# A change to a kernel

A Trainium2 kernel in raw Bass. Each change is traced through the code before it is run; then its result is given, and at the end why.

## The inputs

From the reference program:

~~~python
D_MODEL = 1024
BATCH = 1
SEQ = 512
DEPTH = 2
N_EVEN = (DEPTH + 1) // 2
N_ODD = DEPTH // 2
NORM_EPS = 1e-6
SSD_HEAD_DIM = 64
SSD_HEADS = 16
SSD_GROUPS = 2
SSD_HEADS_PER_GROUP = SSD_HEADS // SSD_GROUPS
SSD_STATE = 128
SSD_CHUNK = 128
CONV_WIDTH = 4
D_SSM = SSD_HEADS * SSD_HEAD_DIM
CONV_DIM = D_SSM + 2 * SSD_GROUPS * SSD_STATE
GLA_HEADS = 4
GLA_KEY_DIM = D_MODEL // 2
GLA_VAL_DIM = D_MODEL
GLA_HEAD_K = GLA_KEY_DIM // GLA_HEADS
GLA_HEAD_V = GLA_VAL_DIM // GLA_HEADS
GLA_GATE_RANK = 16
GLA_GATE_NORM = 16.0
GLA_CHUNK = 64
IN_SIZES = (D_SSM, CONV_DIM, SSD_HEADS, GLA_KEY_DIM, GLA_KEY_DIM, GLA_VAL_DIM, GLA_VAL_DIM, GLA_GATE_RANK)
IN_COLS = sum(IN_SIZES)
MIX_WIDTH = D_SSM + GLA_VAL_DIM
MLA_HEADS = 16
MLA_NOPE = 64
MLA_ROPE = 32
MLA_V = 64
MLA_Q_RANK = 384
MLA_KV_RANK = 256
ROPE_THETA = 10000.0
ATTN_BLOCK = 128
FFN_HIDDEN = -(-(8 * D_MODEL) // (3 * 256)) * 256
DEPTH_2 = 1
HG_HEADS = 8
HG_DK = 128
HG_DV = 128
HG_CHUNK = 64
RET_HEADS = 4
def setup_inputs(seed=0):
    out = dict(first_inputs(seed))
    for name, value in second_inputs(seed + 1).items():
        if name != "x":
            out[name + "_2"] = value
    return out
def setup_inputs(seed=0):
    import zlib
    import numpy as np
    out = dict(_drawn_inputs(seed))
    spreads = {}
    factors = {'ssd_norm': 2.933,
     'gla_norm': 3.985,
     'mix_norm_odd': 5.926,
     'q_lora_norm': 8.0,
     'kv_lora_norm': 6.973,
     'q_nope_norm': 8.0,
     'q_rope_norm': 8.0,
     'k_nope_norm': 8.0,
     'k_rope_norm': 8.0,
     'norm_mix_w_2': 3.226,
     'hg_norm_w_2': 24.043,
     'norm_ffn_w_2': 27.424,
     'final_norm_w_2': 7.752}
    for name, (base, spread) in spreads.items():
        noise = np.random.default_rng([zlib.crc32(name.encode()), seed]).standard_normal(out[name].shape)
        drawn = base * np.exp(spread * noise) if base else spread * noise
        out[name] = jnp.asarray(drawn.astype(out[name].dtype))
    for name, factor in factors.items():
        out[name] = (out[name] * factor).astype(out[name].dtype)
    return out
~~~

## The kernel

This version passes the check below. Parts that the changes do not touch are left out, as marked.

~~~python
import math
from contextlib import ExitStack, nullcontext
import numpy as np
import concourse.bass as bass
from concourse import mybir
F32 = mybir.dt.float32
F32R = mybir.dt.float32r
I32 = mybir.dt.int32
U32 = mybir.dt.uint32
ALU = mybir.AluOpType
ACT = mybir.ActivationFunctionType
AX = mybir.AxisListType
P = 128
T = 512
# ... lines 15 to 26 left out
        self.sem = ctx.enter_context(nc.semaphore(name))
        self.base = 0
    def at(self, n):
        return self.base + n
# ... lines 31 to 41 left out
def const_table():
# ... lines 43 to 54 left out
    for name, top, low in (("q_sum_even", 1.5, 3.0), ("q_sum_odd", 3.0, 1.5)):
        out[name] = np.where(s[None, :] < 64, top, low).astype(f) * out["ones64"]
    keep = np.ones((P, T), f)
    keep[:, ::P] = 0.0
    out["keep"] = keep
# ... lines 60 to 64 left out
    out["mla_sin"] = np.tile(np.sin(ang), (8, 1)).astype(f)
    scale = f(96.0 ** -0.5)
    flat, cos, sin = np.full((64, T), scale, f), out["mla_cos"][0:32] * scale, out["mla_sin"][0:32] * scale
    sin = np.concatenate([-sin[0:16], sin[16:32]])
    out["q_trig_even"] = np.concatenate([flat, cos, sin]).astype(f)
    out["q_trig_odd"] = np.concatenate([cos, sin, flat]).astype(f)
# ... lines 71 to 73 left out
    out["ret_sin"] = np.sin(ang).astype(f)
# ... lines 75 to 101 left out
class Core:
    def __init__(self, nc, ctx, dram):
# ... lines 104 to 109 left out
        self.w_hi = self.sb(ctx, "w_hi", [P, PARTS], F32R)
        self.w_lo = self.sb(ctx, "w_lo", [P, PARTS], F32R)
# ... lines 112 to 119 left out
        self.ps = ctx.enter_context(nc.psum_tensor("ps", [P, 8, T], F32))
# ... lines 121 to 180 left out
        at, n = CONST_AT[name]
        return self.dram["consts"][:, at:at + n]
RS = 7
def start(c, block, x_dram, then, weight, sq):
    at = CONST_AT["ident"][0]
# ... lines 186 to 200 left out
    def _(pool):
        pool.sem_inc(c.lo_done.sem, 2)
        for s in range(2):
            piece = slice(s * SLOT, s * SLOT + D)
            pool.wait_ge(c.hi_done.sem, c.hi_done.at(s + 1))
            pool.tensor_tensor(c.w_lo[:, piece], c.ring[:, piece], c.w_hi[:, piece].bitcast(F32), ALU.subtract
# ... lines 207 to 319 left out
    at = slice(SLOT, SLOT + width)
# ... lines 321 to 323 left out
def low_second(c, pool, width):
    at = slice(SLOT, SLOT + width)
    pool.wait_ge(c.hi_done.sem, c.hi_done.at(2))
    pool.tensor_tensor(c.w_lo[:, at], c.ring[:, at], c.w_hi[:, at].bitcast(F32), ALU.subtract).then_inc(c.lo_done.sem, 1)
class Normal:
# ... lines 329 to 349 left out
    def gpsimd(self, pool):
        c = self.c
        if self.width:
            at = slice(SLOT, SLOT + self.width)
            pool.wait_ge(c.hi_done.sem, c.hi_done.at(2))
            pool.tensor_tensor(c.w_lo[:, at], c.ring[:, at], c.w_hi[:, at].bitcast(F32), ALU.subtract
# ... lines 356 to 396 left out
def start_pieces(c, block, then, more=None):
# ... lines 398 to 406 left out
    def _(pool):
        if then:
            pool.sem_inc(c.lo_done.sem, 2)
        for s, piece in enumerate(then):
            at = slice(s * SLOT, s * SLOT + piece.shape[1])
            pool.wait_ge(c.hi_done.sem, c.hi_done.at(s + 1))
            pool.tensor_tensor(c.w_lo[:, at], c.ring[:, at], c.w_hi[:, at].bitcast(F32), ALU.subtract
# ... lines 414 to 418 left out
        at = slice(s * SLOT, s * SLOT + piece.shape[1])
        arrived(act, (c.slot0_loaded, c.slot1_loaded), s, s)
        act.copy(c.w_hi[:, at], c.ring[:, at]).then_inc(c.hi_done.sem, 1)
def passes(pe, out, w_hi, w_lo, x_hi, x_lo, start, stop):
    pe.matmul(out, w_hi, x_hi, start=start, stop=False)
    pe.matmul(out, w_hi, x_lo, start=False, stop=False)
    return pe.matmul(out, w_lo, x_hi, start=False, stop=stop)
def low_last(c, pe, out, w_hi, w_lo, x_hi, x_lo, n, start, stop, low):
    for k in range(n):
        at = slice(k * P, (k + 1) * P)
# ... lines 429 to 431 left out
    for k in range(n):
        mm = pe.matmul(out, w_lo[:, k * P:(k + 1) * P], x_hi(k), start=False, stop=stop and k == n - 1)
# ... lines 434 to 443 left out
def linear_block(c, ctx, w, kt, nb, hi, lo, dst, add, src, then, beside, root_of, normal, more, extra=(), rest=0,
# ... lines 445 to 481 left out
    with opened(c, run) as block:
# ... lines 483 to 566 left out
        def _(pool):
# ... lines 568 to 575 left out
            def one(i, r, q, m, s):
                pool.wait_ge(c.hi_done.sem, c.hi_done.at(1) + m)
                pool.tensor_tensor(half(c.w_lo, s), raw(s), half(c.w_hi, s).bitcast(F32), ALU.subtract
# ... lines 579 to 596 left out
            def low_then(s):
                nw = then[s].shape[1]
                pool.wait_ge(c.hi_done.sem, c.hi_done.at(1 + s + total))
                pool.tensor_tensor(half(c.w_lo, s, nw), raw(s, nw), half(c.w_hi, s, nw).bitcast(F32), ALU.subtract
# ... lines 601 to 609 left out
        def _(pe):
            if head:
                pe.sem_inc(c.piece_free.sem, 2)
            def one(i, r, q, m, s, first=False, second=False):
# ... lines 614 to 622 left out
                if plain:
                    mm = low_last(c, pe, c.ps[:, bank0 + r, :], half(c.w_hi, s), half(c.w_lo, s), lambda k: hi(q * pt + k),
                                  lambda k: lo(q * pt + k), pt, q == 0, q == np_ - 1, c.lo_done.at(3) + m)
                for k in range(0 if plain else pt):
# ... lines 627 to 637 left out
                    mm = passes(pe, c.ps[:, bank0 + r, :], half(c.w_hi, s)[:, at], half(c.w_lo, s)[:, at],
# ... lines 639 to 717 left out
def linear_tokens(c, w, kt, nb, hi, lo, dst, beside=None, run=None, head=True):
# ... lines 719 to 737 left out
    with opened(c, run) as block:
# ... lines 739 to 757 left out
        def _(pool):
            if not loads:
                pool.sem_inc(c.lo_done.sem, 2)
            def one(i, r, q, m, s):
                at = slice(s * SLOT, s * SLOT + wd)
                pool.wait_ge(c.hi_done.sem, c.hi_done.at(1) + m)
                pool.tensor_tensor(c.w_lo[:, at], c.ring[:, s * SLOT:s * SLOT + wd], c.w_hi[:, at].bitcast(F32), ALU.subtract
# ... lines 765 to 767 left out
        def _(pe):
            if head:
                pe.sem_inc(c.piece_free.sem, 2)
            def one(i, r, q, m, s, first=False):
                pe.wait_ge(c.lo_done.sem, c.lo_done.at(3) + m)
                for t in range(NCH):
                    if q == 0 and not first:
                        pe.wait_ge(c.bank_free.sem, c.bank_free.at(1 + t) + i * NCH)
                    tt = slice(t * P, (t + 1) * P)
                    for k in range(2):
                        at = slice(s * SLOT + k * T, s * SLOT + (k + 1) * T)
                        mm = passes(pe, c.ps[:, 4 * (r ^ flip) + t, :], hi(2 * q + k)[:, tt], lo(2 * q + k)[:, tt],
                                    c.w_hi[:, at], c.w_lo[:, at], q == 0 and k == 0, q == np_ - 1 and k == 1)
# ... lines 781 to 810 left out
class Beside:
# ... lines 812 to 838 left out
    def low(self, pool, m):
        c = self.c
        pool.wait_ge(c.hi_done.sem, c.hi_done.at(1 + m))
        pool.tensor_tensor(self.slot(c.w_lo, m), self.slot(c.ring, m), self.slot(c.w_hi, m).bitcast(F32), ALU.subtract
# ... lines 843 to 848 left out
    def products(self, pe, parts):
        c = self.c
        for n in range(self.part, self.part + parts):
# ... lines 852 to 863 left out
            for j in (2 * (k - DT), 2 * (k - DT) + 1):
                mm = pe.matmul(out, self.slot(c.w_lo, m)[:, j * P:(j + 1) * P], self.hi(j), start=False, stop=j == DT - 1)
# ... lines 866 to 868 left out
    def keep(self, act, m):
        c = self.c
        act.wait_ge(c.piece_free.sem, c.piece_free.at(3 + m))
        act.copy(self.dst(m), c.ps[:, self.banks[m % 2], :]).then_inc(c.bank_free.sem, 1)
        if m + 2 < self.nb:
            self.high(act, m + 2)
# ... lines 875 to 928 left out
class StateSpace:
# ... lines 930 to 947 left out
    def rows(self, ctx):
# ... lines 949 to 953 left out
        self.keep = c.sb(ctx, "keep", [NH, T])
# ... lines 955 to 966 left out
    def sync(self, sp, m):
        c, d = self.c, self.c.dram
        if m == 0:
            sp.dma_start(self.keep[:], c.const("keep")[0:NH, :]).then_inc(self.keep_loaded.sem, 16)
# ... lines 971 to 1005 left out
    def vector(self, dve, i):
        c = self.c
        if i == 0:
# ... lines 1009 to 1019 left out
            dve.tensor_tensor_scan(self.acum[:], self.keep[:], self.a[:], 0.0, ALU.mult, ALU.add).then_inc(self.acum_made.sem, 1)
# ... lines 1021 to 1049 left out
def ssd(c, z, xbc, state, then):
# ... lines 1051 to 1054 left out
    with ExitStack() as ctx:
# ... lines 1056 to 1059 left out
        S = c.sb(ctx, "state", [P, NG, CARRY, T])
# ... lines 1061 to 1068 left out
        with nc.Block() as block:
# ... lines 1070 to 1163 left out
            def _(pool):
# ... lines 1165 to 1177 left out
                pool.tensor_tensor(c.w_lo[:, 0:D], c.ring[:, 0:D], c.w_hi[:, 0:D].bitcast(F32), ALU.subtract
# ... lines 1179 to 1259 left out
def forget_attention(c, q, k, F, v, out, roots, gate, masks, masks_loaded, fill):
# ... lines 1261 to 1263 left out
    with ExitStack() as ctx:
# ... lines 1265 to 1268 left out
        S = c.sb(ctx, "S", [P, 2, CARRY, P])
# ... lines 1270 to 1273 left out
        moved, grown, kept, base_kept = tally("moved"), tally("grown"), tally("kept"), tally("base_kept")
# ... lines 1275 to 1297 left out
        with nc.Block() as block:
# ... lines 1299 to 1302 left out
            def _(pe):
# ... lines 1304 to 1309 left out
                def scores(h, l):
# ... lines 1311 to 1315 left out
                    if l < MASKED:
                        n = level(h, l) - 1
                        if n >= 2:
                            pe.wait_ge(kept.sem, kept.at(n - 1))
# ... lines 1320 to 1391 left out
            def _(act):
# ... lines 1393 to 1415 left out
                fill.keep(act, 0)
                fill.keep(act, 1)
                fill.silu(act, 0)
                fill.keep(act, 2)
                fill.silu(act, 1)
                for a in range(0, H - 2, 2):
                    keep_turn(a)
                    keep_turn(a + 1)
                    fill.keep(act, 3 + a)
# ... lines 1425 to 1431 left out
                    if a < H - 4:
                        fill.keep(act, 4 + a)
# ... lines 1434 to 1448 left out
            def _(dve):
# ... lines 1450 to 1472 left out
                def keep(h, l):
                    n = level(h, l) - 1
                    dve.wait_ge(level_done.sem, level_done.at(n + 1))
                    if n < 4:
                        dve.wait_ge(zeroed.sem, zeroed.at(1))
                        dve.wait_ge(masks_loaded.sem, masks_loaded.at(16))
                    if l == 0 and h >= 4:
                        dve.wait_ge(summed.sem, summed.at(h - 3))
                    masked(h, l, n % 2).then_inc(kept.sem, 1)
# ... lines 1482 to 1501 left out
                for a in range(0, H, 2):
                    decay(a, 0)
                    decay(a + 1, 0)
                    for l in range(1, LV + 1):
                        for h in (a, a + 1):
                            if l <= MASKED:
                                keep(h, l - 1)
# ... lines 1509 to 1544 left out
    c.spend(H * MASKED, level_done, kept)
# ... lines 1546 to 1634 left out
def direct_attention(c, x, v, out, gate, then):
    nc = c.nc
    H, W = 4, 2 * P
    with ExitStack() as ctx:
        kendT = c.sb(ctx, "kendT", [P, 2, T])
        S = c.sb(ctx, "S", [P, 2, 3, W])
        sq = c.sb(ctx, "sq", [P, 2, T])
        tally = c.tally
        scored, kept, turned, turn_kept = tally("scored"), tally("kept"), tally("turned"), tally("turn_kept")
# ... lines 1644 to 1646 left out
        with nc.Block() as block:
# ... lines 1648 to 1653 left out
            def _(pe):
                def cut(t, j):
                    return t[:, j * P:(j + 1) * P]
                def scores(h):
                    if h >= 2:
                        pe.wait_ge(kept.sem, kept.at(2 * (h - 1)))
# ... lines 1660 to 1681 left out
                def outputs(h):
                    pe.wait_ge(kept.sem, kept.at(2 * h + 2))
# ... lines 1684 to 1750 left out
            def _(dve):
                def keep(h):
                    dve.wait_ge(scored.sem, scored.at(h + 1))
                    if h >= 2:
                        dve.wait_ge(summed.sem, summed.at(h - 1))
                    chunks = lambda t, rows: t[rows, h % 2, :].rearrange("p (j t) -> p j t", t=P)
                    up, down = slice(0, 64), slice(64, P)
                    dve.copy_predicated(chunks(x.A, up), x.later[up, :].unsqueeze(1).broadcast_to([64, NCH, P]),
                                        chunks(c.ps, up)).then_inc(kept.sem, 1)
                    dve.copy_predicated(chunks(x.A, down)[:, :, 64:P],
                                        x.later[down, 64:P].unsqueeze(1).broadcast_to([64, NCH, 64]),
                                        chunks(c.ps, down)[:, :, 64:P]).then_inc(kept.sem, 1)
# ... lines 1763 to 1775 left out
                keep(0)
                for h in range(H):
                    if h + 1 < H:
                        keep(h + 1)
# ... lines 1780 to 1782 left out
            def _(pool):
                pool.sem_inc(c.lo_done.sem, 2)
                pool.wait_ge(c.hi_done.sem, c.hi_done.at(1))
                pool.tensor_tensor(c.w_lo[:, 0:D], c.ring[:, 0:D], c.w_hi[:, 0:D].bitcast(F32), ALU.subtract
# ... lines 1787 to 1793 left out
    c.spend(2 * H, kept, o_free, o_squared, gated)
    c.spend(CARRY * H, s_summed, s_made)
    c.started = (2, 1)
class GatedGates:
    def __init__(self, c, ctx, small, B):
        self.c, self.small, self.B = c, small, B
        self.keep = c.sb(ctx, "keep", [P, T])
# ... lines 1801 to 1807 left out
        self.loads = [(self.w2[32:48, :], c.dram["gla_gk_w2"], self.w2_loaded),
                      (self.keep[:], c.const("keep"), self.keep_loaded)]
# ... lines 1810 to 1832 left out
    def vector(self, dve, i):
        c, low = self.c, self.low
        if 4 <= i < 8:
# ... lines 1836 to 1846 left out
            dve.tensor_tensor_scan(self.B[:, k, :], self.keep[:], low[:, k, :], 0.0, ALU.mult, ALU.add
# ... lines 1848 to 1934 left out
def swiglu(c, layer, then, x_in, run, weight, ahead):
# ... lines 1936 to 1941 left out
    with ExitStack() as ctx:
        hid_hi = c.sb(ctx, f"hid_hi{layer}", [P, HT, T], F32R)
        hid_lo = c.sb(ctx, f"hid_lo{layer}", [P, HT, T], F32R)
        with ExitStack() as inner:
# ... lines 1946 to 1948 left out
            with nullcontext(run) as block:
# ... lines 1950 to 1990 left out
                def _(pool):
                    def low(p, m):
                            u, at = m % 2, slice((2 * (m % 2) + m // 2) * D, (2 * (m % 2) + m // 2 + 1) * D)
                            pool.wait_ge(c.hi_done.sem, c.hi_done.at(1 + m) + p * 4)
                            pool.tensor_tensor(c.w_lo[:, at], c.ring[:, u * SLOT:u * SLOT + D], c.w_hi[:, at].bitcast(F32),
# ... lines 1996 to 2006 left out
                    pool.tensor_tensor(c.w_lo[:, 0:DW], c.ring[:, 0:DW], c.w_hi[:, 0:DW].bitcast(F32), ALU.subtract
                                       ).then_inc(c.lo_done.sem, 1)
                @block.tensor
                def _(pe):
                    def tile(m, k):
                        w0 = (2 * (m % 2) + m // 2) * D
                        at = slice(w0 + k * P, w0 + (k + 1) * P)
                        return passes(pe, c.ps[:, (m + 2) % 4, :], c.w_hi[:, at], c.w_lo[:, at], hh(k), hl(k), k == 0, k == DT - 1)
                    def piece(p, m):
# ... lines 2016 to 2018 left out
                        mm = low_last(c, pe, c.ps[:, (m + 2) % 4, :], c.w_hi[:, w0], c.w_lo[:, w0], hh, hl, DT, True, True,
# ... lines 2020 to 2078 left out
def latent_attention(c, then, q, oq, x_in, run):
# ... lines 2080 to 2087 left out
    with ExitStack() as ctx:
        tally = c.tally
        mats_loaded, trig_loaded = tally("mats_loaded"), tally("trig_loaded")
        made, kept, tiles_read = tally("made"), tally("kept"), tally("tiles_read")
        lat_squared, lat_summed, lat_log, lat_rs = (
            tally("lat_squared"), tally("lat_summed"), tally("lat_log"), tally("lat_rs"))
        lat_normed, lat_high, lat_split = tally("lat_normed"), tally("lat_high"), tally("lat_split")
        rope_swapped, rope_turned, rope_made, rope_copied = (
            tally("rope_swapped"), tally("rope_turned"), tally("rope_made"), tally("rope_copied"))
        k_squared, k_summed, k_log, k_rs, k_normed = (
            tally("k_squared"), tally("k_summed"), tally("k_log"), tally("k_rs"), tally("k_normed"))
        q_squared, q_summed, q_log, q_rs, q_normed = (
            tally("q_squared"), tally("q_summed"), tally("q_log"), tally("q_rs"), tally("q_normed"))
        scored, masked, max_made, exp_done = tally("scored"), tally("masked"), tally("max_made"), tally("exp_done")
        turned, turn_kept, weighed = tally("turned"), tally("turn_kept"), tally("weighed")
        inverted, o_kept, o_turned, o_high, o_low = (
            tally("inverted"), tally("o_kept"), tally("o_turned"), tally("o_high"), tally("o_low"))
        key = c.sb(ctx, "k_heads", [P, HEADS, T])
        v = c.sb(ctx, "v", [P, NCH, D])
        trigs = c.sb(ctx, "q_trig", [P, 2, T])
        spare = c.sb(ctx, "spare", [P, T])
        mats = c.sb(ctx, "mats", [P, len(MATS), P])
        nm = c.sb(ctx, "neg_max", [P, 4])
        sm = c.sb(ctx, "row_sum", [P, 8])
        mat = {name: mats[:, m, :] for m, name in enumerate(MATS)}
        lat = v[:].rearrange("p j (a t) -> p (j a) t", t=T)
        kv_hi, kv_lo = c.h_hi[:, 3:5, :], c.h_lo[:, 3:5, :]
        cos, sin, rot = lat[:, 6, :], lat[:, 7, :], q[:, 7, :]
        tail = c.ring[:, PARTS - T:PARTS]
        q_sq = [lat[:, k, :] for k in (0, 1, 3, 4, 5, 7)] + [tail, spare[:]]
        probs = [c.ring[:, at:at + T] for at in (2 * T, 3 * T, SLOT + 2 * T)]
        turns = [tail, spare[:]]
        heads_out = [trigs[:, s, :].rearrange("p (i n) -> p i n", i=NCH) for s in range(2)]
        def kept_at(x):
            return kept.at(x + 1 if x < 6 else 2 * x - 4 if x < 14 else x + 9)
        def split_at(p):
            return c.lo_done.at(3 + p)
        with nullcontext(run) as block:
            @block.sync
            def _(sp):
                at = CONST_AT[MATS[0]][0]
                sp.wait_ge(c.bank_free.sem, c.bank_free.at(2))
                sp.wait_ge(c.squares_added.sem, c.squares_added.at(DT - 1))
                sp.dma_start(mats[:].rearrange("p m n -> p (m n)"), d["consts"][:, at:at + len(MATS) * P]
                             ).then_inc(mats_loaded.sem, 16)
                for p in range(2, np_):
                    if p == 4:
                        for dst, name in ((cos, "mla_cos"), (sin, "mla_sin"), (trigs[:, 0, :], TRIG[0]), (trigs[:, 1, :], TRIG[1])):
                            sp.dma_start(dst, c.const(name)).then_inc(trig_loaded.sem, 16)
                    s = p % 2
                    sp.wait_ge(c.lo_done.sem, split_at(p - 2))
                    sp.dma_start(c.ring[:, s * SLOT:s * SLOT + pieces[p].shape[1]], pieces[p]).then_inc(loaded[s].sem, 16)
                for s, piece in enumerate(then):
                    sp.wait_ge(c.lo_done.sem, split_at(np_ - 1))
                    sp.dma_start(c.ring[:, s * SLOT:s * SLOT + piece.shape[1]], piece).then_inc(loaded[s].sem, 16)
            @block.gpsimd
            def _(pool):
                def low(p):
                    at = slice(p % 2 * SLOT, p % 2 * SLOT + pieces[p].shape[1])
                    pool.wait_ge(c.hi_done.sem, c.hi_done.at(p + 1))
                    pool.tensor_tensor(c.w_lo[:, at], c.ring[:, at], c.w_hi[:, at].bitcast(F32), ALU.subtract
                                       ).then_inc(c.lo_done.sem, 1)
                x_in.last_added(pool)
                low_second(c, pool, 2 * D)
                for p in range(2, 6):
                    low(p)
                pool.wait_ge(rope_made.sem, rope_made.at(1))
# ... lines 2155 to 2163 left out
                for s, piece in enumerate(then):
                    at = slice(s * SLOT, s * SLOT + piece.shape[1])
                    pool.wait_ge(c.hi_done.sem, c.hi_done.at(np_ + s + 1))
                    pool.tensor_tensor(c.w_lo[:, at], c.ring[:, at], c.w_hi[:, at].bitcast(F32), ALU.subtract
                                       ).then_inc(c.lo_done.sem, 1)
            @block.tensor
            def _(pe):
                def latent(x):
                    if x % 2 == 0:
                        pe.wait_ge(c.lo_done.sem, split_at(x // 2))
                    if x >= 2:
                        pe.wait_ge(kept.sem, kept_at(x - 2))
                    w0 = x // 2 % 2 * SLOT + x % 2 * D
                    for k in (3, 4, 0, 1, 2, 5, 6, 7):
                        at = slice(w0 + k * P, w0 + (k + 1) * P)
                        mm = passes(pe, c.ps[:, x % 2, :], c.w_hi[:, at], c.w_lo[:, at], hh(k), hl(k), k == 3, k == 7)
# ... lines 2180 to 2187 left out
                def keys(i):
# ... lines 2189 to 2191 left out
                    if i < 2 or i >= 4:
                        pe.wait_ge(kept.sem, kept_at(4 + i if i < 2 else 2 + i))
                    for k in range(2):
                        at = slice(SLOT + (2 * i + k) * P, SLOT + (2 * i + k + 1) * P)
                        mm = passes(pe, c.ps[:, i % 4, :], c.w_hi[:, at], c.w_lo[:, at], kv_hi[:, k, :], kv_lo[:, k, :],
                                    k == 0, k == 1)
                    mm.then_inc(made.sem, 1)
                def key_sum(i):
                    if i == 0:
                        pe.wait_ge(lat_normed.sem, lat_normed.at(6))
                    if i == 3:
                        pe.wait_ge(rope_turned.sem, rope_turned.at(1))
                    if i >= 4:
                        pe.wait_ge(k_normed.sem, k_normed.at(2 * (i - 3)))
                    pe.wait_ge(k_squared.sem, k_squared.at(i + 1))
                    pe.matmul(c.ps[:, 4 + i % 4, :], mat["ones64"], q[:, 8 + i, :], start=True, stop=True
                              ).then_inc(k_summed.sem, 1)
                def query(h):
                    p = 4 + h // 4
                    if h == 0:
                        pe.wait_ge(lat_split.sem, lat_split.at(5))
                    if h % 4 == 0:
                        pe.wait_ge(c.lo_done.sem, split_at(p))
                    pe.wait_ge(kept.sem, kept_at(10 + h))
                    for k in range(3):
                        w0 = p % 2 * SLOT + (h % 4 * 3 + k) * P
                        at = slice(w0, w0 + P)
                        mm = passes(pe, c.ps[:, h % 4, :], c.w_hi[:, at], c.w_lo[:, at], hh(k), hl(k), k == 0, k == 2)
                    mm.then_inc(made.sem, 1)
                def query_sum(h):
                    if h < 4:
                        pe.wait_ge(k_normed.sem, k_normed.at(2 * (h + 5)))
                    else:
                        pe.wait_ge(q_normed.sem, q_normed.at(h - 3))
                    pe.wait_ge(q_squared.sem, q_squared.at(h + 1))
                    pe.matmul(c.ps[:, 4 + h % 4, :], mat[("q_sum_even", "q_sum_odd")[h % 2]], q_sq[h % 8],
                              start=True, stop=True).then_inc(q_summed.sem, 1)
                def value(o):
                    if o == 0:
                        pe.wait_ge(c.lo_done.sem, split_at(8))
                    pe.wait_ge(kept.sem, kept_at(26 + o))
                    tt = slice(o % 4 * P, (o % 4 + 1) * P)
                    for k in range(2):
                        at = slice((o // 4 * 2 + k) * T, (o // 4 * 2 + k + 1) * T)
                        mm = passes(pe, c.ps[:, o % 4, :], kv_hi[:, k, tt], kv_lo[:, k, tt], c.w_hi[:, at], c.w_lo[:, at],
                                    k == 0, k == 1)
                    mm.then_inc(made.sem, 1)
                def score(n):
                    h, i = items[n]
                    if n < 3:
                        pe.wait_ge(kept.sem, kept_at(34 + n))
                    else:
                        pe.wait_ge(exp_done.sem, exp_done.at(n - 2))
                    if i == 0:
                        pe.wait_ge(q_normed.sem, q_normed.at(h + 1))
                    if n == 0:
                        pe.wait_ge(k_normed.sem, k_normed.at(HEADS))
                        pe.wait_ge(rope_copied.sem, rope_copied.at(2))
                    pe.matmul(c.ps[:, n % 3, 0:(i + 1) * P], q[:, h, i * P:(i + 1) * P], key[:, h, 0:(i + 1) * P],
                              start=True, stop=True).then_inc(scored.sem, 1)
                def turn(n):
                    i = items[n][1]
                    if n == 0:
                        pe.wait_ge(kept.sem, kept_at(37))
                    if n == 1:
                        pe.wait_ge(q_normed.sem, q_normed.at(HEADS))
                    pe.wait_ge(exp_done.sem, exp_done.at(n + 1))
                    if n >= 2:
                        pe.wait_ge(turn_kept.sem, turn_kept.at(n - 1))
                    for j in range(i + 1):
                        mm = pe.transpose(c.ps[:, 3 + n % 2, j * P:(j + 1) * P], probs[n % 3][:, j * P:(j + 1) * P], c.ident)
                    mm.then_inc(turned.sem, 1)
                def weigh(n):
                    h, i = items[n]
                    pe.wait_ge(turn_kept.sem, turn_kept.at(n + 1))
# ... lines 2267 to 2279 left out
                def first_latents():
                    pe.wait_ge(c.lo_done.sem, split_at(0))
                    for x in range(2):
                        for k in range(DT):
                            if x == 0:
                                x_in.ready(pe, k)
                            elif k == DT // 2:
                                x_in.sum(pe)
                            at = slice(x * D + k * P, x * D + (k + 1) * P)
                            mm = passes(pe, c.ps[:, x, :], c.w_hi[:, at], c.w_lo[:, at], hh(k), hl(k), k == 0, k == DT - 1)
                        mm.then_inc(made.sem, 1)
                first_latents()
                pe.wait_ge(mats_loaded.sem, mats_loaded.at(16))
                for x in range(2, 6):
                    latent(x)
                    if x == 2:
                        latent_sum(4, c.ones, (0, 1))
                    if x == 3:
                        latent_sum(5, mat["ones32"], (2,))
                for i in range(8):
                    keys(i)
                    if i == 1:
                        latent_sum(6, c.ones, (3, 4, 5))
                    if i == 3:
                        pe.wait_ge(lat_normed.sem, lat_normed.at(3))
                        pe.matmul(c.ps[:, 7, :], mat["swap"], lat[:, 2, :], start=True, stop=True).then_inc(rope_swapped.sem, 1)
                for g in range(4):
                    for r in range(4):
                        if g < 2:
                            key_sum(4 * g + r)
                        else:
# ... lines 2311 to 2326 stand in the diff
                    turn(n)
                    if n:
                        weigh(n - 1)
                    if n % 8 == 3 and n > 8:
                        turn_out(n // 8 - 1)
                weigh(ni - 1)
                turn_out(7)
            @block.scalar
            def _(act):
                def high(p, s, width):
                    at = slice(s * SLOT, s * SLOT + width)
                    act.copy(c.w_hi[:, at], c.ring[:, at]).then_inc(c.hi_done.sem, 1)
                def high_piece(p):
                    s = p % 2
                    act.wait_ge(loaded[s].sem, loaded[s].at(16 * (p // 2 + 1)))
                    act.wait_ge(made.sem, made.at(used[p - 2]))
                    high(p, s, pieces[p].shape[1])
                def latent_square(k):
                    act.wait_ge(kept.sem, kept_at(k))
                    act.activation(q[:, k, :], lat[:, k, :], ACT.Square).then_inc(lat_squared.sem, 1)
                def latent_log(g):
                    act.wait_ge(lat_summed.sem, lat_summed.at(g + 1))
                    act.activation(c.ps[:, 4 + g, :], c.ps[:, 4 + g, :], ACT.Ln, bias=c.eps[:],
                                   scale=1.0 / (256, 32, 384)[g]).then_inc(lat_log.sem, 1)
                def latent_exp(g):
                    act.wait_ge(lat_log.sem, lat_log.at(g + 1))
                    act.activation(c.ps[:, 4 + g, :], c.ps[:, 4 + g, :], ACT.Exp, scale=-0.5).then_inc(lat_rs.sem, 1)
                def latent_high(dst, k, n):
# ... lines 2355 to 2368 left out
                def query_square(h):
                    act.wait_ge(kept.sem, kept_at(14 + h))
# ... lines 2371 to 2373 left out
                def query_rs(tiles):
                    for h in tiles:
                        act.wait_ge(q_summed.sem, q_summed.at(h + 1))
                        act.activation(c.ps[:, 4 + h % 4, :], c.ps[:, 4 + h % 4, :], ACT.Ln, bias=c.eps[:]
                                       ).then_inc(q_log.sem, 1)
                    for h in tiles:
                        act.wait_ge(q_log.sem, q_log.at(h + 1))
                        act.activation(c.ps[:, 4 + h % 4, :], c.ps[:, 4 + h % 4, :], ACT.Exp, scale=-0.5
                                       ).then_inc(q_rs.sem, 1)
# ... lines 2383 to 2407 left out
                high_piece(3)
                latent_square(3)
                latent_log(1)
                latent_exp(0)
                latent_exp(1)
                latent_square(4)
                act.wait_ge(tiles_read.sem, tiles_read.at(1))
                for k in range(2):
                    latent_high(kv_hi[:, k, :], k, k)
                latent_square(5)
                high_piece(4)
                for i in range(4):
                    key_square(i)
                latent_log(2)
                latent_exp(2)
                key_square(4)
                key_square(5)
                for k in range(3):
                    latent_high(hh(k), 3 + k, 2 + k)
                key_square(6)
                key_square(7)
                for g in range(4):
                    high_piece(5 + g)
                    if g < 2:
                        key_rs(range(4 * g, 4 * g + 4))
                    else:
                        query_rs(range(4 * (g - 2), 4 * (g - 2) + 4))
# ... lines 2435 to 2442 stand in the diff
                    if n + 2 < ni:
                        exp(n + 2)
                    if n in (4, 6):
                        s = n // 2 - 2
                        act.wait_ge(loaded[s].sem, loaded[s].at(16 * ((np_ + 1 - s) // 2 + 1)))
                        act.wait_ge(made.sem, made.at(38))
                        high(np_ + s, s, then[s].shape[1])
                    if n % 8 == 4 and n > 8:
                        out_high(n // 8 - 1)
                out_high(7)
            @block.vector
            def _(dve):
                ch = Chain(c.dve_chain, dve)
                def keep(x, dst, bank):
                    dve.wait_ge(made.sem, made.at(x + 1))
                    dve.tensor_copy(dst, c.ps[:, bank, :]).then_inc(kept.sem, 1)
                def keep_latent(x):
                    dve.wait_ge(made.sem, made.at(x + 1))
                    dve.tensor_tensor(lat[:, x, :], c.ps[:, x % 2, :], c.r[:], ALU.mult).then_inc(kept.sem, 1)
                def latent_norm(k):
                    name, col, g = (("kv_lora_norm", 0, 0), ("kv_lora_norm", 1, 0), ("k_rope_norm", 0, 1),
                                    ("q_lora_norm", 0, 2), ("q_lora_norm", 1, 2), ("q_lora_norm", 2, 2))[k]
                    dve.wait_ge(kept.sem, kept_at(k))
                    dve.wait_ge(lat_rs.sem, lat_rs.at(g + 1))
                    dve.scalar_tensor_tensor(lat[:, k, :], lat[:, k, :], c.col(name, col), c.ps[:, 4 + g, :],
                                             ALU.mult, ALU.mult).then_inc(lat_normed.sem, 1)
                def latent_low(dst, hi, k, n):
                    dve.wait_ge(lat_high.sem, lat_high.at(n + 1))
                    dve.tensor_tensor(dst, lat[:, k, :], hi.bitcast(F32), ALU.subtract).then_inc(lat_split.sem, 1)
                def keep_keys(i):
                    dve.wait_ge(k_squared.sem, k_squared.at(i + 1))
                    dve.tensor_copy(key[0:64, 2 * i, :], c.ps[0:64, i % 4, :]).then_inc(kept.sem, 1)
                    dve.tensor_copy(key[64:P, 2 * i + 1, :], c.ps[64:P, i % 4, :]).then_inc(kept.sem, 1)
                def norm_keys(i):
                    dve.wait_ge(kept.sem, kept_at(6 + i))
                    dve.wait_ge(k_rs.sem, k_rs.at(i + 1))
                    for odd, rows in ((0, slice(0, 64)), (1, slice(64, P))):
                        t = key[rows, 2 * i + odd, :]
                        at = COL_AT["k_nope_norm"][0]
                        dve.scalar_tensor_tensor(t, t, c.cols[rows, at:at + 1], c.ps[rows, 4 + i % 4, :],
                                                 ALU.mult, ALU.mult).then_inc(k_normed.sem, 1)
                def keep_query(h):
                    dve.wait_ge(made.sem, made.at(15 + h))
                    dve.tensor_tensor(q[:, h, :], c.ps[:, h % 4, :], trigs[:, h % 2, :], ALU.mult
                                      ).then_inc(kept.sem, 1)
                def norm_query(h):
                    dve.wait_ge(kept.sem, kept_at(14 + h))
                    dve.wait_ge(q_rs.sem, q_rs.at(h + 1))
                    dve.scalar_tensor_tensor(q[:, h, :], q[:, h, :], c.col(("q_norm_even", "q_norm_odd")[h % 2]),
                                             c.ps[:, 4 + h % 4, :], ALU.mult, ALU.mult).then_inc(q_normed.sem, 1)
                def keep_value(o):
                    keep(30 + o, v[:, o % 4, o // 4 * T:(o // 4 + 1) * T], o % 4)
                def top(n, beside=None):
                    i = items[n][1]
                    dve.wait_ge(scored.sem, scored.at(n + 1))
                    block_ = c.ps[:, n % 3, i * P:(i + 1) * P]
                    dve.tensor_tensor(block_, block_, mat["future"], ALU.add).then_inc(masked.sem, 1)
                    if beside is not None:
                        invert(beside)
                    dve.wait_ge(masked.sem, masked.at(n + 1))
                    dve.reduce_max(nm[:, n % 4:n % 4 + 1], c.ps[:, n % 3, 0:(i + 1) * P], AX.X, negate=True
                                   ).then_inc(max_made.sem, 1)
                def invert(n):
                    s = sm[:, n % 8:n % 8 + 1]
                    dve.wait_ge(exp_done.sem, exp_done.at(n + 1))
                    dve.reciprocal(s, s).then_inc(inverted.sem, 1)
                def keep_out(n):
                    h, i = items[n]
                    dve.wait_ge(inverted.sem, inverted.at(n + 1))
                    dve.wait_ge(weighed.sem, weighed.at(n + 1))
                    k = h // 2
                    if n % 8 == 0 and k >= 2:
                        dve.wait_ge(o_turned.sem, o_turned.at(k - 1))
                    dve.tensor_scalar(heads_out[k % 2][:, i, h % 2 * 64:h % 2 * 64 + 64], c.ps[:, 5 + n % 2, 0:64],
                                      sm[:, n % 8:n % 8 + 1], None, ALU.mult).then_inc(o_kept.sem, 1)
                def out_low(k):
                    dve.wait_ge(o_high.sem, o_high.at(k + 1))
                    dve.tensor_tensor(oq[:, 2 * k + 1, :], c.ps[:, 7, :], oq[:, 2 * k, :].bitcast(F32), ALU.subtract
                                      ).then_inc(o_low.sem, 1)
                dve.wait_ge(c.rstd_done.sem, c.rstd_done.at(1))
                for x in range(4):
                    keep_latent(x)
                for k in range(3):
                    latent_norm(k)
                keep_latent(4)
                for k in range(2):
                    latent_low(kv_lo[:, k, :], kv_hi[:, k, :], k, k)
# ... lines 2530 to 2535 stand in the diff
                keep_keys(5)
                for k in range(3):
# ... lines 2538 to 2574 stand in the diff
                    elif n >= 2:
                        invert(n - 2)
                    if n >= 2:
                        keep_out(n - 2)
                    if n % 8 == 5 and n > 8:
                        out_low(n // 8 - 1)
                for n in (ni - 2, ni - 1):
                    invert(n)
                    keep_out(n)
                out_low(7)
                dve.wait_ge(o_low.sem, o_low.at(8))
                ch.close()
    c.hi_done.close(np_)
    c.lo_done.close(np_ + 2)
    c.slot0_loaded.close(16 * ((np_ + 1) // 2))
    c.slot1_loaded.close(16 * (np_ // 2))
    x_in.close(False)
    c.bank_free.close(2)
    c.started = (2, 2)
def mla(c, x_in, run, joint):
    d = c.dram
    with ExitStack() as ctx:
        q = c.sb(ctx, "q_heads", [P, HEADS, T])
        oq = c.over(q, "o_heads", [P, HEADS, T], F32R)
        latent_attention(c, first_pieces(d["w_o"]), q, oq, x_in, run)
        run = joint.pop_all()
        run.close()
        x_out = Input(c, ctx, lambda k: c.col("ffn_norm1", k))
# ... lines 2603 to 2634 left out
class Rotary:
    def __init__(self, c, ctx, qk):
        self.c, self.qk = c, qk
        self.cos = c.sb(ctx, "cos", [P, T])
        self.sin = c.sb(ctx, "sin", [P, T])
        self.decay = c.sb(ctx, "gammas", [P, 4, T])
        self.tmp = c.sb(ctx, "rotary", [P, 2, T])
        self.trig_loaded, self.decay_loaded = c.tally("trig_loaded"), c.tally("gammas_loaded")
        self.by_sin, self.by_cos, self.turned = c.tally("by_sin"), c.tally("by_cos"), c.tally("turned")
        self.loads = ([(self.cos[:], c.const("ret_cos"), self.trig_loaded), (self.sin[:], c.const("ret_sin"), self.trig_loaded)]
                      + [(self.decay[:, h, :], c.const(f"ret_decay{h}"), self.decay_loaded) for h in range(4)])
    def vector(self, dve):
        dve.wait_ge(self.trig_loaded.sem, self.trig_loaded.at(32))
# ... lines 2648 to 2651 left out
    def turn(self, dve, pairs):
        tmp = self.tmp
        for n in pairs:
# ... lines 2655 to 2657 left out
            dve.tensor_tensor(tmp[:, 0, :], x1, self.sin[:], ALU.mult).then_inc(self.by_sin.sem, 1)
            dve.tensor_tensor(tmp[:, 1, :], x2, self.sin[:], ALU.mult).then_inc(self.by_sin.sem, 1)
# ... lines 2660 to 2665 left out
    def close(self):
        self.c.spend(32, self.trig_loaded)
# ... lines 2668 to 2969 left out
def peer_stream(c, hh, hl, out):
    nc, d = c.nc, c.dram
    w = d["w_peer_q"]
    with ExitStack() as ctx:
# ... lines 2974 to 3007 left out
        top = c.sb(ctx, "largest", [P, 32])
# ... lines 3009 to 3051 left out
        with nc.Block() as block:
# ... lines 3053 to 3140 left out
            def _(act):
# ... lines 3142 to 3156 left out
                def gelu(n, i, kept=True):
                    act.wait_ge(c.mm_done.sem, c.mm_done.at(5 + NQ) + n)
                    if kept:
# ... lines 3160 to 3192 left out
                for i in range(4):
                    high(NQ + 2 + i, (i + 2) % 4)
                    gelu(i, i, kept=i >= 2)
# ... lines 3196 to 3268 left out
            def _(pool):
                def low(m, i):
                    pool.wait_ge(c.hi_done.sem, c.hi_done.at(1) + m)
                    pool.tensor_tensor(at_slot(c.w_lo, i), at_slot(c.ring, i), at_slot(c.w_hi, i).bitcast(F32), ALU.subtract
# ... lines 3273 to 3307 left out
            def _(pe):
                pe.sem_inc(c.mm_done.sem, 4)
                def project(m, i, x0=0, first=False):
# ... lines 3311 to 3319 left out
                    for k in range(DT):
                        mm = pe.matmul(to, c.w_lo[:, at[k]], hh(k)[:, x0:T], start=False, stop=k == DT - 1)
# ... lines 3322 to 3394 left out
                def add(n, i, first=False):
                    pe.wait_ge(v_lo_done.sem, v_lo_done.at(1) + n)
                    pe.wait_ge(weight_lo_done.sem, weight_lo_done.at(5) + n)
                    for k, bank in enumerate(SUM_BANK):
# ... lines 3399 to 3405 left out
                        mm = passes(pe, c.ps[:, bank, :], weight_hi[:, i, tok], weight_lo[:, i, tok], c.w_hi[:, at],
                                    c.w_lo[:, at], first, False)
# ... lines 3408 to 3416 left out
                for k, bank in enumerate(SUM_BANK):
                    t, half = k // 2, k % 2
                    tok = slice(t * P, (t + 1) * P)
                    for i in (2, 3):
# ... lines 3421 to 3424 left out
                        mm = passes(pe, c.ps[:, bank, :], weight_hi[:, i, tok], weight_lo[:, i, tok], c.w_hi[:, at],
                                    c.w_lo[:, at], False, i == 3)
                    mm.then_inc(sum_done.sem, 1)
            @block.vector
            def _(dve):
# ... lines 3430 to 3487 left out
                ch.link(dve.tensor_copy(top[:], heads[:, :, 0]))
                dve.tensor_tensor(heads, heads, top[:].unsqueeze(2).broadcast_to([P, 32, K16]), ALU.subtract
# ... lines 3490 to 3527 left out
                def v_low(n, i):
                    dve.wait_ge(c.hi_done.sem, c.hi_done.at(1 + VP) + n)
                    dve.tensor_tensor(at_slot(c.w_lo, i), at_slot(c.ring, i), at_slot(c.w_hi, i).bitcast(F32), ALU.subtract
# ... lines 3531 to 3696 left out
~~~

## The check

Each version is built for the chip and then run in the instruction-level simulator with its race detector on. The run must end, and the outputs must be finite and agree with the reference within bounds. A version can fail by a data race, a semaphore race, a deadlock, NaN or inf, wrong values, a read of memory that it has not written, or a refusal by the build. The simulator fills memory that was never written with NaN and refuses most reads of bytes that still belong to an earlier tile. The race detector takes semaphore waits and drains, with what follows from them, as order. Queue order serves between TensorE's matmuls and transposes, except in the row-tile case below; on another engine it does not order a compute instruction's write after an earlier compute instruction's read, whatever the distance. It also counts as data races, when nothing orders them, two engines on one PSUM bank and 32-partition quadrant, reads included; two matmuls from different row tiles of one tiling mode into one bank and quadrant; and two Pool instructions in which different Q7 cores both read or both write the same 16 partitions, the cores being counted from each operand's start partition. A wait on an engine's compute instruction covers its earlier compute instructions. Most reads of SBUF or PSUM bytes last written under another tensor's name are refused, padding included.

## Change 1, to the kernel above

~~~diff
--- before.py
+++ after.py
@@ -2311,16 +2311,19 @@
                             query_sum(4 * (g - 2) + r)
                     for r in range(4):
                         query(4 * g + r)
+                value(0)
+                value(1)
                 for r in range(4):
                     query_sum(8 + r)
-                for o in range(6):
+                for o in range(2, 7):
                     value(o)
-                for r in range(4):
-                    query_sum(12 + r)
-                value(6)
+                score(0)
+                query_sum(12)
+                query_sum(13)
+                score(1)
+                query_sum(14)
+                query_sum(15)
                 value(7)
-                score(0)
-                score(1)
                 for n in range(ni):
                     if n + 2 < ni:
                         score(n + 2)
@@ -2435,8 +2438,9 @@
                     for r in range(4):
                         query_square(4 * g + r)
                 query_rs(range(8, 12))
-                query_rs(range(12, 16))
                 exp(0)
+                query_rs(range(12, 14))
+                query_rs(range(14, 16))
                 exp(1)
                 for n in range(ni):
                     keep_turn(n)
@@ -2530,6 +2534,9 @@
                 keep_latent(5)
                 for i in range(4):
                     keep_keys(i)
+                dve.wait_ge(trig_loaded.sem, trig_loaded.at(64))
+                dve.wait_ge(rope_swapped.sem, rope_swapped.at(1))
+                dve.tensor_tensor(rot, c.ps[:, 7, :], sin, ALU.mult).then_inc(rope_turned.sem, 1)
                 for k in range(3):
                     latent_norm(3 + k)
                 keep_keys(4)
@@ -2538,37 +2545,31 @@
                     latent_low(hl(k), hh(k), 3 + k, 2 + k)
                 keep_keys(6)
                 keep_keys(7)
-                dve.wait_ge(trig_loaded.sem, trig_loaded.at(64))
-                dve.wait_ge(rope_swapped.sem, rope_swapped.at(1))
-                dve.tensor_tensor(rot, c.ps[:, 7, :], sin, ALU.mult).then_inc(rope_turned.sem, 1)
                 ch.link(dve.tensor_tensor(lat[:, 2, :], lat[:, 2, :], cos, ALU.mult))
                 dve.wait_ge(rope_turned.sem, rope_turned.at(1))
                 dve.tensor_tensor(lat[:, 2, :], lat[:, 2, :], rot, ALU.add).then_inc(rope_made.sem, 1)
-                for h in range(4):
+                for h in range(8):
+                    norm_keys(h)
                     keep_query(h)
-                for i in range(4):
-                    norm_keys(i)
-                for g in range(1, 4):
+                for g in range(2, 4):
                     for r in (0, 2):
                         keep_query(4 * g + r)
                         keep_query(4 * g + r + 1)
-                        if g == 1:
-                            norm_keys(4 + r)
-                            norm_keys(5 + r)
-                        else:
-                            norm_query(4 * (g - 2) + r)
-                            norm_query(4 * (g - 2) + r + 1)
+                        norm_query(4 * (g - 2) + r)
+                        norm_query(4 * (g - 2) + r + 1)
                 for r in (0, 2):
                     keep_value(r)
                     keep_value(r + 1)
                     norm_query(8 + r)
                     norm_query(9 + r)
-                for o in range(4, 8):
-                    keep_value(o)
+                keep_value(4)
+                keep_value(5)
+                top(0)
+                keep_value(6)
+                top(1)
+                keep_value(7)
                 for h in range(12, 16):
                     norm_query(h)
-                top(0)
-                top(1)
                 for n in range(ni):
                     if n + 2 < ni:
                         top(n + 2, n - 2 if n >= 2 else None)
~~~

### Trace

1. The diff by hunk.
- Tensor queue: `value(0)`, `value(1)` go ahead of `query_sum(8..11)`; `value(2..6)` follow, then `score(0)`, `query_sum(12)`, `(13)`, `score(1)`, `query_sum(14)`, `(15)`, `value(7)`. Touches banks 0 to 7, `made`, `scored`, `q_summed`.
- Scalar queue: `exp(0)` goes ahead of `query_rs` 12 and 13, then 14 and 15.
- Vector queue, early: the `rot` product from bank 7 moves to just after `keep_keys(3)`, with its two waits.
- Vector queue, middle: `norm_keys(h)` and `keep_query(h)` alternate for h 0 to 7.
- Vector queue, late: `top(0)` sits between `keep_value(5)` and `(6)`; `top(1)` between `(6)` and `(7)`.

2. Moved `rot` product. Does it hang? It waits for `trig_loaded.at(64)`; the sync queue issues those four loads at p == 4, after waiting only for `split_at(0)` and `split_at(1)`. It also waits for `rope_swapped.at(1)`, raised after `keys(3)`, which needs `lat_normed.at(3)`. That is `latent_norm(0..2)`, earlier on the vector queue. `keys(2)` and `keys(3)` have no kept wait. The product writes `q[:, 7, :]`, while the printed latent squares write `q[:, 0..5]` and `key_sum` reads `q[:, 8 + i]`. Bank 7 is next written by `key_sum(3)`, which waits for `rope_turned.at(1)`. The later sum into lat 2 keeps its own wait. Nothing breaks here.

3. Alternating key norms. Does `norm_keys(0)` ahead of `keep_query(0)` close a cycle? It needs `k_rs.at(1)`, from `key_rs(0..3)`, which needs `key_sum` 0 to 3. Those precede `query(0)` on the tensor queue and wait on squares, `lat_normed.at(6)` and `rope_turned`, none of them query work. `norm_keys(4)` needs `key_rs(4..7)`, fed by `key_sum(4..7)`, whose greatest wait is `k_normed.at(8)`, met by `norm_keys(3)`. The scalar queue reaches it after squares that need `kept_at(14..17)`, which `keep_query(0..3)` have already given, although the exact guard line for those squares is left out. `query(4)` waits for `kept_at(14)` = 23, which is `keep_query(0)`. The order of increments on `kept` is unchanged, so `kept_at` still names the right tiles.

4. Value tiles: where do they land? `keep_value(o)` writes `v[:, o % 4, o // 4 * T:...]`. And `lat = v[:].rearrange("p j (a t) -> p (j a) t", t=T)`, so the target is lat number 2·(o%4) + o//4:
- o=0 → lat 0; o=1 → lat 2; o=2 → lat 4; o=3 → lat 6;
- o=4 → lat 1; o=5 → lat 3; o=6 → lat 5; o=7 → lat 7.

The query squares live in the same tensor: `q_sq = [lat[:, k, :] for k in (0, 1, 3, 4, 5, 7)] + [tail, spare[:]]`, read as `q_sq[h % 8]`. So h=8 reads lat 0, h=9 lat 1, h=10 lat 3, h=11 lat 4, h=12 lat 5, h=13 lat 7, h=14 tail, h=15 spare.

5. Is `keep_value(0)`, writing lat 0, ordered after `query_sum(8)`, reading lat 0? `keep_value(0)` calls `keep(30, ...)`, whose only wait is `made.at(31)`. That count is raised by the last matmul of `value(0)`. In the new queue `value(0)` precedes `query_sum(8)`, so the wait says nothing about that sum. The preceding vector instruction is `norm_query(7)`, which waits for `q_rs.at(8)`. That needs `q_summed.at(8)`, meaning `query_sum(7)`, one short. `value(0)` itself waits for `split_at(8)` and `kept_at(26)`, neither of which depends on sum 8.
Only `norm_query(8)` waits on something following from `query_sum(8)`, and it comes after `keep_value(1)`. Nothing therefore orders the vector write of lat 0 with the tensor read of lat 0. The earlier order had all four sums in front of `value(0)`, so `made.at(31)` covered them.

6. Could the square for h=8 be placed elsewhere, saving it? The reader line is printed: `q_sq[h % 8]` with h=8 gives `lat[:, 0, :]`. The square's writer is in left-out lines, but the reader's address does not depend on them.

7. The other value tiles. lat 2 (`keep_value(1)`) and lat 6 (`keep_value(3)`) hold no square. lat 4 is written after `value(2)`, behind `query_sum(11)`, so it is ordered. lat 1 and lat 3 follow sums 9 and 10 likewise. lat 5 is written by `keep_value(6)`, which waits for `made.at(37)`, raised by `value(6)`. In the new queue that precedes `query_sum(12)`, the reader of lat 5. Before it on the vector queue, `top(0)` waits for `scored.at(1)`, and `score(0)` also precedes `query_sum(12)`. A second unordered pair. lat 7 follows `query_sum(13)` and is covered by `value(7)`.

8. Scores: banks and progress. `score(0)` writes bank 0 after `kept_at(34)`, `keep_value(4)`, the last use of bank 0. `score(1)` writes bank 1 after `kept_at(35)`. `query_sum(12)` to `(15)` need `q_normed.at(9)` to `at(12)`, all from norms ahead of `top(0)`. `exp(0)` needs `top(0)`, whose inputs precede it, and `query_rs(12, 13)` follow sums that do not wait for the probabilities. `top(1)` needs `score(1)`, behind `query_sum(13)`, which needs square 13 and `q_normed.at(10)`, both available. No cycle appears.

9. Probability space. `probs[0]` is `ring[2T:3T]`, and the ring part of piece 8 has been split by then, since `value(0)` waited for `split_at(8)` and `exp(0)` descends from `score(0)`. `tail`, reused by the first turned block, is written after `turn(0)`, which is behind `query_sum(14)`. These hold.

10. Weighing. The Trainium skill (Architecture, The Big Picture) says engines run independently and synchronise only through semaphores, so queue positions on two engines order nothing. The lat 0 pair lacks any semaphore path on every schedule, and the lat 5 pair likewise. Wrong sums for query heads 8 and 12 could follow if the write wins, but the unordered access is certain and comes first. No hang or build refusal turned up. The forecast is a data race between `keep_value(0)` on the vector engine and `query_sum(8)` on the tensor engine over lat 0.

Verdict before the run: it fails with a data race (chance of passing: 3 in 100).

### Result

The version failed with a data race.

~~~text
RaceCondition: Single-core race (core 0)
WRITE(v_61) without proper synchronization with prior op READ(v_61) which is PE instruction #3736, but this WRITE is only synchronized with PE instructions through #3729.
Prior Instruction I-5464 :  PE Matmult wait:S[acum_stored_2]>=25 out=[dt.float32@ps_set+2048:[[4096, 128], [1, 512]]] in=[dt.float32@v_61_set:[[4096, 128], [1, 512]], dt.float32@mats_64_set+512:[[768, 128], [1, 128]]] start_tensor_calc=True stop_tensor_calc=True tile_size=(128, 128) tile_position=(0, 0)  update:S[keep_loaded_1]++1
Current Instruction I-7081 : DVE TensorCopy wait:S[decay_loaded0_3]>=55 out=[dt.float32@v_61_set:[[4096, 128], [1, 512]]] in=[dt.float32@ps_set:[[4096, 128], [1, 512]]]  update:S[carried_loaded_7]++1
~~~

## Trying a fix

Step 5 found this: the unguarded write is `keep_value(0)`; the read, PE #3736, is `query_sum(8)` (bank 4), and the write is ordered only through #3729. Step 7's lat 5 pair is the same slip. Waiting on `q_summed` for sums 8 and 12 keeps the new order.

~~~diff
--- before.py
+++ after.py
@@ -2496,4 +2496,6 @@
                                              c.ps[:, 4 + h % 4, :], ALU.mult, ALU.mult).then_inc(q_normed.sem, 1)
                 def keep_value(o):
+                    if o in (0, 6):
+                        dve.wait_ge(q_summed.sem, q_summed.at(9 if o == 0 else 13))
                     keep(30 + o, v[:, o % 4, o // 4 * T:(o // 4 + 1) * T], o % 4)
                 def top(n, beside=None):
~~~

Counts 9 and 13 are raised by `query_sum(8)` and `query_sum(12)` themselves, so each write follows its reader. Those sums need `q_normed.at(5)` and `at(9)`, from norms already earlier on the vector queue, and `score(0)` needs only `keep_value(4)` and earlier work, so no cycle appears. No increment is added or moved. A second fault in left-out lines, hidden by the first, remains the main risk; the early probabilities are the likeliest place. Chance of passing: 88 in 100.

The patched version passed the check.

The pass shows that the two waits together suffice under the simulator; the patched version was not run on a chip. They cure the fault: each adds just the missing order. The wait for count 13 was not tested alone, but it closes the pair of step 7. Given up is the overlap of `keep_value(0)` with `value(1)` and `query_sum(8)`, and of `keep_value(6)` with `query_sum(12)`. By the printed code, putting `query_sum(8)` ahead of `value(0)` and `query_sum(12)` ahead of `value(6)` would also order both pairs.

## Why change 1 failed

The rule comes from the message and the check: a write must be synchronised with the prior read of its bytes, and a wait on a tensor instruction covers that queue's work only up to it. Before the change, `query_sum(8)` stood ahead of `value(0)` and `query_sum(12)` ahead of `value(6)`, so each copy's own `made` count covered its reader.

The Trainium skill's architecture page says engines are ordered only by semaphores, so on a chip the copy may overwrite the squares before they are summed (not run).

The trace in hindsight. The forecast was right, and by the true cause. Step 5 decided it, with step 4's map of lat numbers. Recounted: `kept_at(14)` = 23, `kept_at(34)` = 43, `q_normed.at(9)` to `at(12)`, and `k_normed.at(8)`.

One detail of step 2 is false: the sync queue does not wait "only" for `split_at(0)` and `split_at(1)` before the four loads, since the same block first waits for `c.bank_free.at(2)` and `c.squares_added.at(DT - 1)`. In step 5, "Only `norm_query(8)`" is too narrow: `keep_value(2)` waits for `made.at(33)`, which also lies behind `query_sum(8)`. Both come after the copy at fault, so the forecast rests on neither.

Step 3 is also wrong that the guard line for the squares that need `kept_at(14..17)` is left out: `query_square` prints `act.wait_ge(kept.sem, kept_at(14 + h))`, and only the rest of its body is left out. The guards of the key squares, on which step 3 leans as well, are left out. Step 7's second pair is not named by the message; the patched version orders it with a wait of its own. The message does not settle steps 2, 3, 8 and 9; the patch leaves the moved `rot` product, the alternating norms and the tensor order as they were, and the patched version clears the check.

To carry over. When producers are moved ahead of other work on one queue, list each buffer that the consumer of the moved result overwrites, through every view of it, and check that some wait at or ahead of the overwriting instruction still covers the last reader on that queue.
